# A change to a kernel

A Trainium2 kernel in raw Bass. Each change is traced through the code before it is run; then its result is given, and at the end why.

## The inputs

From the reference program:

~~~python
D_MODEL = 1024
BATCH = 1
SEQ = 256
DEPTH = 2
CHUNK = 64
N_A_LAYERS = DEPTH // 2
N_B_LAYERS = DEPTH - N_A_LAYERS
RWKV_HEAD = 64
RWKV_HEADS = D_MODEL // RWKV_HEAD
DECAY_LORA = 64
A_LORA = 64
GATE_LORA = 160
LNX_EPS = 64e-5
DA_HEAD_DIM = 64
DA_HEADS = D_MODEL // (2 * DA_HEAD_DIM)
DA_V_DIM = 2 * DA_HEAD_DIM
ROPE_DIM = DA_HEAD_DIM // 4
ROPE_THETA = 500000.0
Q_BLOCK = 128
SUBLN_EPS = 1e-5
D_FF = ((8 * D_MODEL + 3 * 256 - 1) // (3 * 256)) * 256
NORM_EPS = 1e-6
DEPTH_2 = 1
GRID_W = 64
CTX_LEN = 256
HG_DIM = 128
HG_WIDTH = D_MODEL // 2
HG_HEADS = HG_WIDTH // HG_DIM
MLP_WIDTH = D_MODEL - HG_WIDTH
MLP_HEADS = 4
MLP_DIM = MLP_WIDTH // MLP_HEADS
MLP_CHUNK = 128
SCAN_CHUNK = 32
MIX_WIDTH = HG_WIDTH + MLP_WIDTH
PROJ_WIDTH = 5 * HG_WIDTH + 2 * MLP_WIDTH
D_FF_2 = 2816
CONV_W = 3
EPS = 1e-6
_drawn_inputs = setup_inputs
def setup_inputs(seed=0):
    out = dict(first_inputs(seed))
    for name, value in second_inputs(seed + 1).items():
        if name != "x":
            out[name + "_2"] = value
    return out
def setup_inputs(seed=0):
    import zlib
    import numpy as np
    out = dict(_drawn_inputs(seed))
    spreads = {}
    factors = {'rw_w1': 3.411,
     'rw_w2': 3.428,
     'rw_lnx_w': 4.044,
     'kv_g': 3.62,
     'k_norm_g': 5.536,
     'da_q_norm_g': 5.339,
     'da_lam_q2': 3.422,
     'da_subln_g': 5.789,
     'ctx_2': 8.0,
     'c_ctx_2': 8.0,
     'b_ada_2': 3.47,
     'norm_mix_2': 2.689,
     'norm_ffn_2': 2.844,
     'hg_norm_2': 6.037,
     'sgu_norm_g_2': 4.995,
     'sgu_norm_b_2': 8.0,
     'b_spatial_2': 5.621,
     'conv_b_2': 8.0}
    for name, (base, spread) in spreads.items():
        noise = np.random.default_rng([zlib.crc32(name.encode()), seed]).standard_normal(out[name].shape)
        drawn = base * np.exp(spread * noise) if base else spread * noise
        out[name] = __import__('jax').numpy.asarray(drawn.astype(out[name].dtype))
    for name, factor in factors.items():
        out[name] = (out[name] * factor).astype(out[name].dtype)
    return out
~~~

## The kernel

This version passes the check below. Parts that the changes do not touch are left out, as marked.

~~~python
import concourse.bass as bass
from concourse import mybir
from contextlib import ExitStack
import math
import numpy as np
F32 = mybir.dt.float32
F32R = mybir.dt.float32r
I32 = mybir.dt.int32
ALU = mybir.AluOpType
ACT = mybir.ActivationFunctionType
AXX = mybir.AxisListType.X
P = 128
D = 1024
KT = D // P
S = 256
TT = S // P
CH = 64
FF = 2816
FT = FF // P
# ... lines 20 to 22 left out
DECAY_SCALE = math.exp(-0.5)
LAM_INIT = 0.8 - 0.6 * math.exp(-0.3 * 1)
# ... lines 25 to 33 stand in the diff
        ("norm_ffn", 8), ("norm_final", 8), ("k_norm", 1), ("q_norm", 1), ("subln", 1), ("hg_norm", 4),
        ("conv_b", FT), ("conv_w", 9 * FT), ("b_ada", 48), ("c", 16)]
# ... lines 36 to 38 left out
def offsets(table):
    at, out = 0, {}
    for name, n in table:
        out[name] = (at, n)
        at += n
    return out, at
# ... lines 45 to 47 left out
W_AT, N_WIDE = offsets([("lora1", 1), ("lora2", 1), ("k", 2), ("r", 2), ("v", 2), ("o", 2), ("gu0", 11), ("kv", 4), ("aq", 2),
                        ("awo", 2), ("gu1", 11), ("ada", 12), ("in", 7), ("mo", 2), ("gu2", 11)])
IN_ORDER = (0, 1, 3, 2, 4, 5, 6)
IN_TOKENS = (3, 6)
# ... lines 52 to 66 stand in the diff
    wide("av", 2, "kv", 2)
    wide("ctx", 3, "in")
# ... lines 69 to 83 stand in the diff
        sbuf_at = [(nc.sbuf_base + 63) // 64 * 64]
        def sb(name, shape, dt=F32):
            place_of[name] = sbuf_at[0]
            sbuf_at[0] += (math.prod(shape[1:]) * 4 + 63) // 64 * 64
            return nc.alloc_sbuf_tensor_at(name, shape, dt, offset=place_of[name])
        def rounded(name, of, shape):
            return nc.alloc_sbuf_tensor_at(name, shape, F32R, offset=place_of[of])
        sems = {}
        def sem(name):
# ... lines 93 to 100 stand in the diff
        buf = [sb(f"buf{i}", [P, KT, S]) for i in range(12)]
# ... lines 102 to 108 stand in the diff
            return col[:, COL_AT[name][0] + i:COL_AT[name][0] + i + n]
        def const(name, i=0, n=P):
            return con[:, CON_AT[name][0] + i:CON_AT[name][0] + i + n]
        def flat(t):
            return t[:, :, :].rearrange("p a b -> p (a b)")
        def piece(t, j):
            return flat(t)[:, 512 * j:512 * (j + 1)]
# ... lines 116 to 123 left out
        def place(key):
            b = len(order) % NBANK
            jobs[key] = (b, uses[b])
            uses[b] += 1
            order.append(key)
# ... lines 129 to 159 left out
        for cb in range(KT):
# ... lines 161 to 195 left out
        place(("norm", 1))
        for c in range(11):
            plan_gu(0, c)
# ... lines 199 to 207 stand in the diff
        for j in range(4):
            place(("aksum", j))
        plan_tokens("av", 0, [("av", 0), ("av", 1)])
# ... lines 211 to 213 left out
        plan_tokens("av", 1, [("av", 2), ("av", 3)])
        for j in range(4):
            place(("aqrot", j))
        for h in range(8):
            place(("s", h, 0))
            place(("s", h, 1))
            if h % 2 == 0 and h < 6:
                plan_tokens("ctx", h // 2, [("ctx", h // 2, 0), ("ctx", h // 2, 1)])
# ... lines 222 to 272 left out
        place(("norm", 7))
        full = [sem(f"bank_full{b}") for b in range(NBANK)]
        free = [sem(f"bank_free{b}") for b in range(NBANK)]
        slot_full = [sem(f"slot_full{r}") for r in range(RING)]
        def bank_of(key):
            return banks[jobs[key][0]]
        def wait_full(eng, key):
            b, use = jobs[key]
            eng.wait_ge(full[b], use + 1)
# ... lines 282 to 284 left out
        def wait_unit(eng, u):
            end = unit_end[u]
            if end[0] == "unit_used":
# ... lines 288 to 311 stand in the diff
            def go(self, ins):
                self.n += 1
                ins.then_inc(self.sem, 1)
            def settle(self):
                self.eng.wait_ge(self.sem, self.n)
            def step(self, ins):
                self.go(ins)
                self.settle()
# ... lines 320 to 341 left out
        ROWS_X, GRID = S // 64, 64
# ... lines 343 to 348 stand in the diff
        v_t, y_t = buf[7], buf[3]
# ... lines 350 to 390 left out
        ada = tiny[:, 0:96].rearrange("p (e c) -> p e c", c=2)
# ... lines 392 to 405 left out
        ISS = CH ** -0.5
# ... lines 407 to 429 stand in the diff
                sp.wait_ge(sem("out_done"), 16 * KT)
            @block.tensor
            def _(pe):
                mm = nc.tensor.matmul
# ... lines 434 to 438 left out
                def close(ins, key):
                    ins.then_inc(full[jobs[key][0]], 1)
                def arrived(stage, i, half):
                    u = UNIT_NO[(stage, i, half)]
                    pe.wait_ge(sem("unit_low"), u + 1)
                    return unit_views(u)[1:]
# ... lines 445 to 453 left out
                def norm(n):
# ... lines 455 to 500 left out
                def down_proj(n):
                    for cb in range(KT):
                        bank = open_bank(("dn", n, cb))
                        for half in range(2):
                            w = arrived(f"dn{n}", cb, half)
                            for k in range(FT // 2):
                                f = FT // 2 * half + k
                                if cb == 0:
                                    pe.wait_ge(sem("act_ready"), FT * n + f + 1)
                                last = split_mm(bank[:, 0:S], [z[:, k, :] for z in w], (act_low(f), act_high(f)), f == 0, f == FT - 1)
                            if half:
                                close(last, ("dn", n, cb))
# ... lines 513 to 515 left out
                norm(0)
                wl0, wl1 = arrived("lora1", 0, 0), arrived("lora1", 0, 1)
                for i, (c0, m, src) in enumerate([(0, 64, 0), (64, 64, 1), (128, 128, 2), (256, 32, 2)]):
                    bank = open_bank(("l1", i))
                    for kt in range(KT):
                        wait_part(f"mix{src}", kt)
# ... lines 522 to 544 stand in the diff
                project("r", "mix4")
                for c in range(2):
                    tokens("v", c, [("v", 2 * c), ("v", 2 * c + 1)], "mix5", c == 0)
                for name, src in (("bt", b_t), ("kt", k_t)):
                    pe.wait_ge(sem("tilde_ready"), 2 if name == "bt" else 3)
                    for j in range(2):
                        bank = open_bank((name, j))
                        for i in range(4):
                            last = nc.tensor.transpose(bank[:, i * P:(i + 1) * P], src[:, 4 * j + i, 0:P], ident)
                        close(last, (name, j))
                pe.wait_ge(sem("tilde_ready"), 4)
                for pair in PAIRS:
# ... lines 557 to 586 left out
                    for l in range(1, LEV):
                        for g in pair:
# ... lines 589 to 592 left out
                            for j in range(4):
                                s_ = slice(j * P, (j + 1) * P)
                                last = mm(bank[:, s_], nm[:, s_], xt[:, s_], start=True, stop=True)
                            close(last, ("y", g, l))
                        for g in pair:
# ... lines 598 to 604 left out
                            for j in range(4):
                                s_ = slice(j * P, (j + 1) * P)
                                last = mm(bank[:, s_], x[:, s_], y[:, s_], start=True, stop=True)
                            close(last, ("dxt", g, l))
                        if l < LEV - 1:
                            for g in pair:
                                nm, x, xt, y = (work[:, g % 2, i, :] for i in range(4))
                                bank = open_bank(("dx", g, l))
                                for j in range(4):
                                    s_ = slice(j * P, (j + 1) * P)
                                    last = mm(bank[:, s_], y[:, s_], x[:, s_], start=True, stop=True)
                                close(last, ("dx", g, l))
                    for what in ("q0", "sa0", "st", "q1", "sa1", "yt"):
                        for g in pair:
# ... lines 619 to 650 left out
                            else:
                                for hd in range(2):
                                    o = hd * CH
                                    for c in range(2):
                                        dst = bank[o:o + CH, c * P:(c + 1) * P]
                                        mm(dst, (sa0, sa1)[c][:, o:o + CH], sc[:, 2 * c + hd, P:2 * P], start=True, stop=False)
                                        last = mm(dst, v_tokf[:, c, g * P + o:g * P + o + CH], sc[:, 2 * c + hd, 3 * P:4 * P],
                                                  start=False, stop=c == 0)
                                        if c:
                                            last = mm(dst, st[:, o:o + CH], r_t[:, g, P:S], start=False, stop=True)
                            close(last, key)
# ... lines 662 to 664 left out
                sums_over("yvar", const("head_sum"), y_sq, lambda j: pe.wait_ge(sem("y_sq"), j + 1))
# ... lines 666 to 672 stand in the diff
                            last = mm(bank[:, 2 * i + which:2 * i + which + 1], ada_acc(c)[:, which, i * P:(i + 1) * P], one_col,
                                      start=True, stop=True)
                    close(last, ("ada", c))
                for c in range(11):
                    gate_up(0, c)
# ... lines 678 to 686 stand in the diff
                sums_over("aksum", const("head_sum"), k_sq, lambda j: pe.wait_ge(sem("head_sq"), 1))
                tokens("av", 0, [("av", 0), ("av", 1)], "hkv", False)
                sums_over("akrot", const("rope_swap"), ak_t, lambda j: pe.wait_ge(sem("head_normed"), 1))
                sums_over("aqsum", const("head_sum"), q_sq, lambda j: pe.wait_ge(sem("head_sq"), 2))
                tokens("av", 1, [("av", 2), ("av", 3)], "hkv", False)
                sums_over("aqrot", const("rope_swap"), aq_t, lambda j: pe.wait_ge(sem("head_normed"), 2))
                def values(h):
# ... lines 694 to 698 left out
                    close(last, ("pt", h))
# ... lines 700 to 704 left out
                for i in range(4):
                    wait_freed(pe, ("av", i))
# ... lines 707 to 811 left out
                for j in range(2):
                    pe.wait_ge(sem("go_sq"), j + 1)
                    bank = open_bank(("gsum", j))
                    close(mm(bank[:, :], const("ones"), o_sq[:, 2 * j:2 * j + 2, :].rearrange("p a b -> p (a b)"), start=True, stop=True),
                          ("gsum", j))
                project("mo", "mix")
                norm(6)
# ... lines 819 to 821 left out
                norm(7)
            @block.scalar
            def _(eng):
# ... lines 825 to 827 left out
                def release(ins, key):
                    ins.then_inc(free[jobs[key][0]], 1)
# ... lines 830 to 843 stand in the diff
                        act_(piece(high_of(name), j), piece(value_of(name), j), ACT.Copy).then_inc(sem("part_high"), 1)
                def norm(n, src):
                    act_(flat(NORM_SQ[n]), flat(src), ACT.Square).then_inc(sem("norm_sq"), 1)
                    wait_freed(eng, ("norm", n))
# ... lines 848 to 853 left out
                def tokens_out(stage, c, keys, dst):
                    ahead(stage, c, 0)
# ... lines 856 to 859 left out
                def rsqrt_piece(key, dst, n, eps):
                    wait_full(eng, key)
                    ins = act_(dst, bank_of(key)[:, :], ACT.Ln, scale=1.0 / n, bias=eps)
# ... lines 863 to 865 left out
                def gate_high(n, f):
                    eng.wait_ge(sem("act_raw"), FT * n + f + 1)
                    act_(act_high(f), act_value(f), ACT.Copy).then_inc(sem("act_high"), 1)
                def ffn(n, between=lambda c: None):
                    for f in range(FT):
                        key = ("gu", n, f)
                        wait_full(eng, key)
                        if f >= 4:
                            eng.wait_ge(sem("act_raw"), FT * n + f - 3)
# ... lines 875 to 877 left out
                        if f % 2:
                            between(f // 2)
                def down(n):
                    for cb in range(KT):
                        for half in range(2):
                            ahead(f"dn{n}", cb, half)
                    for cb in range(KT):
                        wait_freed(eng, ("dn", n, cb))
                eng.dma_start(resid[:, :, :], x_t).then_inc(sem("x_in"), 16)
# ... lines 887 to 895 stand in the diff
                    m, f = [(64, ACT.Tanh), (64, ACT.Copy), (128, ACT.Sigmoid), (32, ACT.Sigmoid)][i]
                    wait_full(eng, ("l1", i))
                    release(act_(lora[0:m, i, :], bank_of(("l1", i))[0:m, 0:S], f), ("l1", i))
                lora_in(0)
                lora_in(1)
# ... lines 901 to 907 stand in the diff
                    key = ("l2", cb)
                    wait_full(eng, key)
                    own.go(act_(w_t[:, cb, :], bank_of(key)[:, 0:S], ACT.Sigmoid, bias=pcol("w0", cb)))
                    release(act_(a_t[:, cb, :], bank_of(key)[:, S:2 * S], ACT.Sigmoid, bias=pcol("a0", cb)), key)
                proj_out("k", k_t)
                eng.wait_ge(sem("kk_ready"), 1)
                act_(flat(buf[1]), flat(kk_t), ACT.Square).then_inc(sem("kk_sq"), 1)
                parts("mix5")
                for j in range(4):
                    wait_full(eng, ("r", j))
                    if j == 0:
                        for i in range(4):
                            wait_full(eng, ("l2g", i))
                    release(act_(piece(r_t, j), bank_of(("r", j))[:, :], ACT.Copy), ("r", j))
                    ahead("r", j // 2, j % 2)
                    if j == 0:
                        eng.wait_ge(sem("kk_floor"), 4)
                        act_(flat(buf[1]), flat(buf[1]), ACT.Sqrt).then_inc(sem("kk_root"), 1)
                tokens_out("v", 0, [("v", 0), ("v", 1)], lambda t: v_tokf[:, t, 0:512])
                eng.wait_ge(sem("cum_ready"), 1)
                act_(flat(w_t), flat(w_t), ACT.Exp, scale=-DECAY_SCALE).then_inc(sem("decay_a"), 1)
# ... lines 929 to 941 left out
                for pair in PAIRS:
# ... lines 943 to 947 left out
                    for what in ("q0", "sa0", "q1", "sa1", "yt"):
                        for g in pair:
                            key = (what, g)
                            wait_full(eng, key)
                            if what == "yt":
                                dst, src = y_t[:, g, :], bank_of(key)[:, 0:S]
                            else:
                                i = {"q0": 0, "sa0": 1, "q1": 3}.get(what)
                                dst = work[:, g % 2, 3, 0:P] if i is None else work[:, g % 2, 0, i * P:(i + 1) * P]
                                src = bank_of(key)[:, 0:P]
# ... lines 958 to 970 left out
                norm(1, resid)
                parts("ffn0")
                eng.dma_start(ctx_r[:, :, :], ctx_t).then_inc(sem("ctx_in"), 16)
# ... lines 974 to 979 stand in the diff
                norm(3, resid)
# ... lines 981 to 985 left out
                act_(flat(k_sq), flat(ak_t), ACT.Square).then_inc(sem("head_sq"), 1)
# ... lines 987 to 991 left out
                act_(flat(q_sq), flat(aq_t), ACT.Square).then_inc(sem("head_sq"), 1)
                tokens_out("av", 0, [("av", 0), ("av", 1)], lambda t: av_tok[:, t, 0:512])
# ... lines 994 to 1024 left out
                def context_gates(c):
                    if c == 1:
                        for d in range(2):
                            for t in range(TT):
                                wait_freed(eng, ("ctx", d, t))
# ... lines 1030 to 1139 left out
            def _(pool):
# ... lines 1141 to 1145 left out
                for pair in PAIRS:
                    for l in range(LEV):
                        for g in pair:
# ... lines 1149 to 1154 left out
                            elif l == 1:
                                wait_full(pool, ("nt", g))
                                pool.wait_ge(sem("x_ready"), g + 1)
                            else:
# ... lines 1159 to 1164 stand in the diff
                    b = 1 << l
                    pool.wait_ge(sem("wgt_exp"), 2 * l + 2)
# ... lines 1167 to 1169 left out
                    own.step(add(sl, sl, pr[:, :, b - 1:b].to_broadcast([P, n, b]), ALU.add))
                    own.go(add(pr, pr, pl[:, :, b - 1:b].to_broadcast([P, n, b]), ALU.add))
                    pl, pr = halves(pre_t, 1, b)
                    sl, sr = halves(suf_t, 1, b)
                    own.step(add(pr, pr, sl[:, :, 0:1].to_broadcast([P, n, b]), ALU.add))
                    add(sl, sl, sr[:, :, 0:1].to_broadcast([P, n, b]), ALU.add).then_inc(sem("sums_ready"), 1)
# ... lines 1176 to 1180 left out
            def _(eng):
# ... lines 1182 to 1184 left out
                def release(ins, key):
                    ins.then_inc(free[jobs[key][0]], 1)
                def split_to(n):
                    while done[0] < min(n, len(UNITS)):
                        u = done[0]
                        eng.wait_ge(sem("unit_high"), u + 1)
                        raw, low, hi = unit_views(u)
# ... lines 1192 to 1198 stand in the diff
                def lows(name):
                    for j in range(4):
                        low_piece(name, j)
                def emit(ins, kt):
                    if kt % 2:
                        ins.then_inc(sem("part_raw"), 1)
                    else:
                        own.go(ins)
                def norm_root(n):
                    wait_full(eng, ("norm", n))
                    release(v.tensor_scalar(rstd[:, :], bank_of(("norm", n))[:, 0:S], 1.0 / D, NORM_EPS, ALU.mult, ALU.add), ("norm", n))
                    eng.wait_ge(sem("norm_root"), n + 1)
                    own.step(v.reciprocal(rstd[:, :], rstd[:, :]))
                def norm_apply(src, name, gain_col):
# ... lines 1213 to 1222 left out
                def down_resid(n, add):
# ... lines 1224 to 1229 left out
                    for cb in range(KT):
                        wait_freed(eng, ("dn", n, cb))
                def plain_add(cb, bank):
                    return v.tensor_tensor(resid[:, cb, :], resid[:, cb, :], bank, ALU.add)
                def gated(n, f, cols):
                    key = ("gu", n, f)
                    eng.wait_ge(sem("gate"), FT * n + f + 1)
                    v.tensor_tensor(act_value(f), gate_tmp(f), bank_of(key)[:, cols], ALU.mult).then_inc(sem("act_raw"), 1)
                def act_low_part(n, f):
                    key = ("gu", n, f)
                    eng.wait_ge(sem("act_high"), FT * n + f + 1)
                    v.tensor_tensor(act_low(f), act_value(f), act_high(f).bitcast(F32), ALU.subtract).then_inc(sem("act_ready"), 1)
                    eng.sem_inc(free[jobs[key][0]], 1)
                def ffn(n, gname, between=lambda c: None):
# ... lines 1244 to 1246 left out
                    for f in range(FT):
                        ahead(f"gu{n}", f // 2, f % 2)
# ... lines 1249 to 1256 stand in the diff
                for ap, value in ((one_col, 1.0), (eps_norm, NORM_EPS), (eps_lnx, LNX_EPS), (eps_sub, SUBLN_EPS)):
                    own.go(v.memset(ap, value))
                own.go(v.tensor_scalar(one_minus_ka, pcol("k_a", 0, 8), -1.0, 1.0, ALU.mult, ALU.add))
# ... lines 1260 to 1262 left out
                own.settle()
                own.go(v.tensor_tensor(hh_t[:, :, 1:S], h_t[:, :, 0:S - 1], h_t[:, :, 1:S], ALU.subtract))
                own.step(v.tensor_scalar(hh_t[:, :, 0:1], h_t[:, :, 0:1], -1.0, None, ALU.mult))
                def mix(m):
                    if m >= 2:
                        wait_full(eng, last_mix[m - 2])
                    for kt in range(KT):
# ... lines 1270 to 1283 stand in the diff
                for j in range(4):
                    key = ("l2g", j)
                    wait_full(eng, key)
                    release(v.tensor_copy(piece(g_t, j), bank_of(key)[:, :]), key)
                for cb in range(KT):
                    wait_freed(eng, ("l2", cb))
                eng.wait_ge(sem("scan_mask"), 1)
                own.step(v.tensor_tensor_scan(cum_t, grow_t, flat(w_t), 0.0, ALU.mult, ALU.add))
# ... lines 1292 to 1300 left out
                v.tensor_tensor(flat(w_t), cum_t, flat(w_t), ALU.subtract).then_inc(sem("cum_ready"), 1)
# ... lines 1302 to 1308 left out
                for kt in range(KT):
                    ins = v.tensor_scalar(kk_t[:, kt, :], k_t[:, kt, :], pcol("k_k", kt), None, ALU.mult)
                    own.go(ins) if kt < KT - 1 else ins.then_inc(sem("kk_ready"), 1)
# ... lines 1312 to 1324 left out
                v.tensor_tensor(flat(kk_t), flat(kk_t), flat(buf[1]), ALU.mult).then_inc(sem("kk_unit"), 1)
# ... lines 1326 to 1341 left out
                v.scalar_tensor_tensor(flat(kk_t), flat(kk_t), -1.0, flat(w_t), ALU.mult, ALU.mult).then_inc(sem("tilde_ready"), 1)
                eng.wait_ge(sem("decay_bk"), 1)
                v.tensor_tensor(flat(b_t), flat(b_t), cum_t, ALU.mult).then_inc(sem("tilde_ready"), 1)
                eng.wait_ge(sem("bonus_in"), 8)
                v.tensor_tensor(flat(k_t), flat(k_t), cum_t, ALU.mult).then_inc(sem("tilde_ready"), 1)
                ahead("v", 1, 0)
                eng.wait_ge(sem("decay_r"), 1)
                v.tensor_tensor(flat(r_t), flat(r_t), grow_t, ALU.mult).then_inc(sem("tilde_ready"), 1)
# ... lines 1350 to 1352 left out
                for pair in PAIRS:
# ... lines 1354 to 1360 left out
                    for g in pair:
                        nm, x, xt, y = (work[:, g % 2, i, :].rearrange("p (j n) -> p j n", j=4) for i in range(4))
                        eng.wait_ge(sem(f"nm_ready{g % 2}"), LEV * (g // 2) + 1)
                        v.tensor_tensor(x, nm, spread(ident, [P, 4, P]), ALU.add).then_inc(sem("x_ready"), 1)
# ... lines 1365 to 1401 left out
                for j in range(4):
# ... lines 1403 to 1406 left out
                    own.settle()
                    for kt in two:
                        own.go(v.scalar_tensor_tensor(y_t[:, kt, :], y_t[:, kt, :], pcol("lnx_b", kt), a_t[:, kt, :], ALU.add, ALU.add))
                    own.settle()
                    v.tensor_tensor(piece(y_t, j), piece(y_t, j), piece(g_t, j), ALU.mult).then_inc(sem("part_raw"), 1)
                    if j:
# ... lines 1413 to 1441 stand in the diff
                    n = 2 if c < 4 else 1
                    release(v.tensor_tensor(ada[:, 4 * c:4 * c + 4, 0:n], bank_of(key)[:, 0:8].rearrange("p (e c) -> p e c", c=2)[:, :, 0:n],
                                            pcol("b_ada", 4 * c, 4).unsqueeze(2).to_broadcast([P, 4, n]), ALU.add), key)
                def gain_of(i, which, part, g):
                    own.step(v.scalar_tensor_tensor(gain[:, 8 * i:8 * i + 8].unsqueeze(2), ada[:, 8 * part:8 * part + 8, which:which + 1], 1.0,
                                                    pcol(g, 0, 8).unsqueeze(2), ALU.add, ALU.mult))
                def modulated(src, name, i, which, part):
                    for kt in range(KT):
                        own.go(v.scalar_tensor_tensor(value_of(name)[:, kt, :], src[:, kt, :], gain[:, 8 * i + kt:8 * i + kt + 1], rstd[:, :],
                                                      ALU.mult, ALU.mult))
                    for kt in range(KT):
                        if kt == 0:
# ... lines 1454 to 1472 stand in the diff
                norm_root(3)
# ... lines 1474 to 1480 left out
                v.tensor_reduce(lam_t, lam_tmp, AXX, ALU.add).then_inc(sem("lam_in"), 1)
# ... lines 1482 to 1491 left out
                def rope(i):
# ... lines 1493 to 1501 left out
                    v.tensor_tensor(flat(z), flat(z), flat(turn_t), ALU.add).then_inc(sem("roped"), 1)
# ... lines 1503 to 1543 left out
                for h in range(8):
# ... lines 1545 to 1547 left out
                    if h % 2 == 0 and h < 6:
                        ahead("ctx", h // 2, 0)
                    if h >= 2:
                        attend_out(h - 2)
                    if h % 2 == 0 and h < 6:
                        ahead("ctx", h // 2, 1)
# ... lines 1554 to 1556 left out
                for j in range(4):
# ... lines 1558 to 1560 left out
                    if j:
# ... lines 1562 to 1568 stand in the diff
                                wait_freed(eng, ("ctx", d, t))
                                wait_full(eng, ("ctx", 2, t))
                        v.scalar_tensor_tensor(c_log, cf, -1.0, cf, ALU.mult, ALU.max).then_inc(sem("gate_abs"), 1)
                    if c == 2:
                        eng.wait_ge(sem("gate_log1p"), 1)
                        eng.wait_ge(sem("gate_k"), 1)
                        v.scalar_tensor_tensor(cf, cf, 0.0, c_log, ALU.min, ALU.subtract).then_inc(sem("ctx_log"), 1)
                    if c == 6:
                        for d in range(2):
                            for t in range(TT):
                                wait_freed(eng, ("csum", d, t))
                        v.tensor_tensor(ck, ck, cf, ALU.mult).then_inc(sem("ctx_k"), 1)
                ffn(1, "g_ffn1", side1)
# ... lines 1582 to 1605 left out
                v.tensor_tensor(qd_t[:, 0:4, :], k_x[:, 0:4, :], k_x[:, 4:8, :], ALU.add).then_inc(sem("diag_ready"), 1)
                q_v = lambda b: q_x.rearrange("p h (n r b) -> p (h n) r b", r=2, b=b)
                def level_weights(l):
                    b = 1 << l
                    eng.wait_ge(sem("wgt_exp"), 2 * l + 2)
                    for d in range(2):
# ... lines 1612 to 1615 left out
                        ins = v.tensor_tensor(wr, wr, right, ALU.mult)
                        own.go(ins) if d == 0 else ins.then_inc(sem("wgt_ready"), 1)
# ... lines 1618 to 1660 left out
                v.tensor_scalar(bna[:, :, 1:2], bna[:, :, 1:2], NORM_EPS, None, ALU.add).then_inc(sem("vv_var"), 1)
# ... lines 1662 to 1669 left out
                v.tensor_tensor(vv_x, vv_x, spread(prow("sgu_b"), [P, TT, 512]), ALU.add).then_inc(sem("vv_ready"), 1)
                for j in range(2):
                    key = ("z", j)
                    wait_full(eng, key)
                    for i in range(2):
                        h = 2 * j + i
                        dst = mix_t[:, HG + h, :].rearrange("p (t n) -> p t n", t=TT)
                        ins = v.tensor_tensor(dst, bank_of(key)[:, i * S:(i + 1) * S].rearrange("p (t n) -> p t n", t=TT),
# ... lines 1678 to 1692 left out
                for j in range(4):
# ... lines 1694 to 1696 left out
                    for i in range(2):
                        kt = 2 * j + i
                        ins = v.scalar_tensor_tensor(resid[:, kt, :], bank_of(key)[:, i * S:(i + 1) * S], ada[:, 16 + kt, 0:1], resid[:, kt, :],
# ... lines 1700 to 1706 left out
                for f in range(FT):
                    ahead("gu2", f // 2, f % 2)
                    acc = gate_tmp(f).rearrange("p (r c) -> p r c", c=GRID)
                    eng.wait_ge(sem("grid_in"), f + 1)
                    for n, (i, j) in enumerate(TAPS):
# ... lines 1712 to 1715 left out
                        else:
                            ins = v.scalar_tensor_tensor(acc, view, tap, acc, ALU.mult, ALU.add)
                            own.step(ins) if n < 8 else ins.then_inc(sem("conv_done"), 1)
# ... lines 1719 to 1741 left out
    rope, half = CH // 4, CH // 8
# ... lines 1743 to 1772 left out
def layout(x):
    g = {k: np.asarray(v) for k, v in x.items()}
    lora1 = np.zeros((1, P, CHUNK), np.float32)
    l1 = np.concatenate([g["rw_w1"][0], g["rw_a1"][0], g["rw_g1"][0]], 1)
    lora1[0, :, 0:KT * 288] = l1.reshape(KT, P, 288).transpose(1, 0, 2).reshape(P, -1)
    lora2 = np.zeros((1, P, 4, D), np.float32)
    lora2[0, 0:64, 0], lora2[0, 0:64, 1] = g["rw_w2"][0], g["rw_a2"][0]
    lora2[0, :, 2], lora2[0, 0:32, 3] = g["rw_g2"][0][0:P], g["rw_g2"][0][P:]
    wide = [lora1, lora2.reshape(1, P, CHUNK)]
# ... lines 1782 to 1785 left out
    down = [down_chunks(g["ffn_w_down"][0]), down_chunks(g["ffn_w_down"][1]), down_chunks(g["w_down_2"][0])]
# ... lines 1787 to 1814 left out
~~~

## The check

Each version is built for the chip and then run in the instruction-level simulator with its race detector on. The run must end, and the outputs must be finite and agree with the reference within bounds. A version can fail by a data race, a semaphore race, a deadlock, NaN or inf, wrong values, a read of memory that it has not written, or a refusal by the build. The simulator fills memory that was never written with NaN and refuses most reads of bytes that still belong to an earlier tile. The race detector takes semaphore waits and drains, with what follows from them, as order. Queue order serves between TensorE's matmuls and transposes, except in the row-tile case below; on another engine it does not order a compute instruction's write after an earlier compute instruction's read, whatever the distance. It also counts as data races, when nothing orders them, two engines on one PSUM bank and 32-partition quadrant, reads included; two matmuls from different row tiles of one tiling mode into one bank and quadrant; and two Pool instructions in which different Q7 cores both read or both write the same 16 partitions, the cores being counted from each operand's start partition. A wait on an engine's compute instruction covers its earlier compute instructions. Most reads of SBUF or PSUM bytes last written under another tensor's name are refused, padding included.

## Change 1, to the kernel above

~~~diff
--- before.py
+++ after.py
@@ -25,9 +25,10 @@
 NORM_EPS = 1e-6
 LNX_EPS = 64e-5
 SUBLN_EPS = 1e-5
-RING = 3
 CHUNK = KT * 512
 HALF = CHUNK // 2
+RING = 5
+HIGHS = 3
 NBANK = 8
 COLS = [("g_mix0", 8), ("g_mix1", 8), ("g_ffn0", 8), ("g_ffn1", 8), ("mu", 48), ("w0", 8), ("a0", 8),
         ("k_k", 8), ("k_a", 8), ("r_k", 8), ("lnx_w", 8), ("lnx_b", 8), ("kv_g", 8), ("norm_mix", 8),
@@ -52,15 +53,11 @@
 def stream():
     out = []
     def wide(stage, n, name=None, first=0):
-        out.extend((stage, i, "wide", W_AT[name or stage][0] + first + i) for i in range(n))
+        out.extend((stage, i, half, "wide", W_AT[name or stage][0] + first + i) for i in range(n) for half in range(2))
     def down(n):
-        out.extend((f"dn{n}", i, "down", KT * n + i) for i in range(KT))
-    for stage, n in (("lora1", 1), ("lora2", 1), ("k", 2), ("r", 2), ("v", 2), ("o", 2)):
+        out.extend((f"dn{n}", i, half, "down", KT * n + i) for i in range(KT) for half in range(2))
+    for stage, n in (("lora1", 1), ("k", 2), ("r", 2), ("v", 2), ("o", 2), ("gu0", 11)):
         wide(stage, n)
-    for i in range(12):
-        if i < 11:
-            out.append(("gu0", i, "wide", W_AT["gu0"][0] + i))
-        out.append(("ada", i, "wide", W_AT["ada"][0] + i))
     down(0)
     wide("ak", 2, "kv")
     wide("aq", 2)
@@ -69,15 +66,22 @@
     wide("awo", 2)
     wide("gu1", 11)
     down(1)
-    out.extend(("in", i, "wide", W_AT["in"][0] + c) for i, c in enumerate(IN_ORDER))
+    out.extend(("in", i, half, "wide", W_AT["in"][0] + c) for i, c in enumerate(IN_ORDER) for half in range(2))
     wide("mo", 2)
     wide("gu2", 11)
     down(2)
     return out
-CHUNKS = stream()
-CHUNK_NO = {(stage, i): n for n, (stage, i, _, _) in enumerate(CHUNKS)}
-UNITS = [(n, half) for n, c in enumerate(CHUNKS) if c[0] not in ("lora2", "ada") for half in range(2)]
-UNIT_NO = {(CHUNKS[n][0], CHUNKS[n][1], half): u for u, (n, half) in enumerate(UNITS)}
+UNITS = stream()
+UNIT_NO = {unit[:3]: u for u, unit in enumerate(UNITS)}
+N_ADA = W_AT["ada"][1]
+def unit_shape(stage, i):
+    if stage == "lora1":
+        return KT // 2, 288
+    if stage[:2] == "dn":
+        return FT // 2, P
+    if stage in ("v", "av", "ctx") or (stage == "in" and i in IN_TOKENS):
+        return KT // 2, 512
+    return KT, S
 def build(nc, wide, down, x_t, ctx_t, cols, cons, rows, w_sp, out):
     with ExitStack() as ctx:
         place_of = {}
@@ -93,8 +97,8 @@
             if name not in sems:
                 sems[name] = ctx.enter_context(nc.semaphore(name))
             return sems[name]
-        ring = sb("ring", [P, RING, CHUNK])
-        high = sb("high", [P, 2, HALF], F32R)
+        ring = sb("ring", [P, RING, HALF])
+        high = sb("high", [P, HIGHS, HALF], F32R)
         resid = sb("resid", [P, KT, S])
         col = sb("col", [P, NCOL])
         con = sb("con", [P, NCON])
@@ -102,7 +106,7 @@
         rstd = sb("rstd", [P, S])
         tiny = sb("tiny", [P, 640])
         work = sb("work", [P, 2, 4, 512])
-        ring_r = rounded("ring_r", "ring", [P, RING, CHUNK])
+        ring_r = rounded("ring_r", "ring", [P, RING, HALF])
         part = [rounded(f"part{i}", f"buf{i}", [P, KT, S]) for i in range(12)]
         banks = [ctx.enter_context(nc.psum_tensor(f"bank{i}", [P, 512], F32)) for i in range(NBANK)]
         def pcol(name, i=0, n=1):
@@ -199,9 +203,9 @@
             if c >= 1:
                 place(("ada", c - 1))
         place(("ada", 10))
+        place(("ada", 11))
         place(("norm", 2))
         plan_down(0)
-        place(("ada", 11))
         place(("norm", 3))
         plan_proj("ak")
         plan_proj("aq")
@@ -288,24 +292,11 @@
                 eng.wait_ge(sem("unit_used"), end[1])
             else:
                 wait_full(eng, end)
-        def wait_slot(eng, n):
-            eng.wait_ge(slot_full[n % RING], 16 * (n // RING + 1))
-        KT_HALVES = ("lora1", "v", "av", "ctx")
+        def wait_slot(eng, u):
+            eng.wait_ge(slot_full[u % RING], 16 * (u // RING + 1))
         def unit_views(u):
-            n, half = UNITS[u]
-            stage, i = CHUNKS[n][:2]
-            hi = high[:, u % 2, :]
-            if stage == "lora1":
-                w, n_cols = 4 * 288, 288
-            elif stage[:2] == "dn":
-                w, n_cols = FT // 2 * P, P
-            elif stage in KT_HALVES or (stage == "in" and i in IN_TOKENS):
-                w, n_cols = HALF, 512
-            else:
-                slots = [t[:, n % RING, :].rearrange("p (k n) -> p k n", k=KT)[:, :, S * half:S * (half + 1)] for t in (ring, ring_r)]
-                return *slots, hi.rearrange("p (k n) -> p k n", k=KT)
-            slots = [t[:, n % RING, w * half:w * (half + 1)] for t in (ring, ring_r)] + [hi[:, 0:w]]
-            return [t.rearrange("p (k n) -> p k n", n=n_cols) for t in slots]
+            k, n = unit_shape(*UNITS[u][:2])
+            return [t[:, 0:k * n].rearrange("p (k n) -> p k n", n=n) for t in (ring[:, u % RING], ring_r[:, u % RING], high[:, u % HIGHS])]
         class Lane:
             def __init__(self, eng, name):
                 self.eng, self.sem, self.n = eng, sem(name), 0
@@ -343,6 +334,7 @@
         h_t, hh_t = buf[0], buf[1]
         k_t, r_t, a_t, w_t, g_t, v_tok = buf[4], buf[5], buf[6], buf[7], buf[8], buf[9]
         lora = buf[5]
+        lora_out = [buf[9], buf[4]]
         kk_t, b_t = buf[0], buf[1]
         grow_t, cum_t = (work[:, i, :, :].rearrange("p a b -> p (a b)") for i in range(2))
         bk_tok = flat(buf[2])
@@ -407,23 +399,21 @@
         HG_SCALE = float(P) ** -0.5
         def ada_acc(c):
             return work[:, c % 2, 0:2, :]
+        def ada_w(half):
+            return buf[9 + half][:, :, :].rearrange("p (k a) n -> p k (a n)", k=KT // 2)
         with nc.Block() as block:
             @block.sync
             def _(sp):
                 sp.dma_start(con[:, :], cons).then_inc(sem("con_in"), 16)
-                for n, (stage, i, which, at) in enumerate(CHUNKS):
-                    if n >= RING:
-                        before, k = CHUNKS[n - RING][:2]
-                        if before == "ada":
-                            sp.wait_ge(sem("ada_read"), k + 1)
-                        elif before == "lora2":
-                            wait_full(sp, ("l2g", 3))
-                        else:
-                            wait_unit(sp, UNIT_NO[(before, k, 1)])
-                    if which == "wide":
-                        sp.dma_start(ring[:, n % RING, :], wide[at]).then_inc(slot_full[n % RING], 16)
+                for u, (stage, i, half, which, at) in enumerate(UNITS):
+                    if u >= RING:
+                        wait_unit(sp, u - RING)
+                    k, n = unit_shape(stage, i)
+                    if n == S:
+                        src = wide[at].rearrange("p (k n) -> p k n", k=KT)[:, :, n * half:n * (half + 1)]
                     else:
-                        sp.dma_start(ring[:, n % RING, 0:FT * P], down[at]).then_inc(slot_full[n % RING], 16)
+                        src = (wide if which == "wide" else down)[at][:, k * n * half:k * n * (half + 1)].rearrange("p (k n) -> p k n", n=n)
+                    sp.dma_start(unit_views(u)[0], src).then_inc(slot_full[u % RING], 16)
                 for t in range(KT):
                     sp.wait_ge(sem("out_ready"), t + 1)
                     sp.dma_start(out[:, t, :], resid[:, t, :]).then_inc(sem("out_done"), 16)
@@ -522,23 +512,22 @@
                         w = (wl0, wl1)[kt // 4]
                         last = split_mm(bank[0:m, 0:S], [z[:, kt % 4, c0:c0 + m] for z in w], tile_of(f"mix{src}", kt), kt == 0, kt == KT - 1)
                     close(last, ("l1", i))
-                n = CHUNK_NO[("lora2", 0)]
-                wait_slot(pe, n)
-                w = ring[:, n % RING, :].rearrange("p (k n) -> p k n", k=4)
+                w = [lora_out[i // 2][:, 4 * (i % 2):4 * (i % 2) + 4, :].rearrange("p a b -> p (a b)") for i in range(4)]
+                pe.wait_ge(sem("lora2_in"), 32)
                 wait_freed(pe, ("l1", 0))
                 wait_freed(pe, ("l1", 1))
                 for cb in range(KT):
                     bank = open_bank(("l2", cb))
-                    mm(bank[:, 0:S], w[0:64, 0, cb * P:(cb + 1) * P], lora[0:64, 0, :], start=True, stop=True)
-                    close(mm(bank[:, S:2 * S], w[0:64, 1, cb * P:(cb + 1) * P], lora[0:64, 1, :], start=True, stop=True), ("l2", cb))
+                    mm(bank[:, 0:S], w[0][0:64, cb * P:(cb + 1) * P], lora[0:64, 0, :], start=True, stop=True)
+                    close(mm(bank[:, S:2 * S], w[1][0:64, cb * P:(cb + 1) * P], lora[0:64, 1, :], start=True, stop=True), ("l2", cb))
                 wait_freed(pe, ("l1", 2))
                 wait_freed(pe, ("l1", 3))
                 for j in range(4):
                     bank = open_bank(("l2g", j))
                     for half in range(2):
                         cb = 2 * j + half
-                        mm(bank[:, half * S:(half + 1) * S], w[:, 2, cb * P:(cb + 1) * P], lora[:, 2, :], start=True, stop=False)
-                        last = mm(bank[:, half * S:(half + 1) * S], w[0:32, 3, cb * P:(cb + 1) * P], lora[0:32, 3, :], start=False, stop=True)
+                        mm(bank[:, half * S:(half + 1) * S], w[2][:, cb * P:(cb + 1) * P], lora[:, 2, :], start=True, stop=False)
+                        last = mm(bank[:, half * S:(half + 1) * S], w[3][0:32, cb * P:(cb + 1) * P], lora[0:32, 3, :], start=False, stop=True)
                     close(last, ("l2g", j))
                 project("k", "mix3")
                 sums_over("kksum", const("head_sum"), buf[1], lambda j: pe.wait_ge(sem("kk_sq"), 1))
@@ -666,7 +655,7 @@
                 project("o", "y")
                 norm(1)
                 def ada_sum(c):
-                    pe.wait_ge(sem("ada_read"), c + 1)
+                    pe.wait_ge(sem("ada_read"), 2 * c + 2)
                     bank = open_bank(("ada", c))
                     for i in range(4):
                         for which in range(2 if c < 4 else 1):
@@ -678,9 +667,9 @@
                     if c >= 1:
                         ada_sum(c - 1)
                 ada_sum(10)
+                ada_sum(11)
                 norm(2)
                 down_proj(0)
-                ada_sum(11)
                 norm(3)
                 project("ak", "hkv")
                 project("aq", "hq")
@@ -830,14 +819,14 @@
                 def split_to(n):
                     while done[0] < min(n, len(UNITS)):
                         u = done[0]
-                        wait_slot(eng, UNITS[u][0])
-                        if u >= 2:
-                            wait_unit(eng, u - 2)
+                        wait_slot(eng, u)
+                        if u >= HIGHS:
+                            wait_unit(eng, u - HIGHS)
                         raw, _, hi = unit_views(u)
                         act_(hi, raw, ACT.Copy).then_inc(sem("unit_high"), 1)
                         done[0] += 1
                 def ahead(stage, i, half):
-                    split_to(UNIT_NO[(stage, i, half)] + 3)
+                    split_to(UNIT_NO[(stage, i, half)] + HIGHS + 1)
                 def parts(name):
                     for j in range(4):
                         eng.wait_ge(sem("part_raw"), part_value(name, j))
@@ -887,9 +876,12 @@
                 eng.dma_start(col[:, :], cols).then_inc(sem("col_in"), 16)
                 eng.dma_start(prow("lam"), rows[0:1, 1536:NROW].partition_broadcast(P)).then_inc(sem("lam_rows_in"), 16)
                 eng.wait_ge(sem("x_in"), 16)
+                lora2 = [wide[W_AT["lora2"][0]][:, HALF * i:HALF * (i + 1)] for i in range(2)]
+                eng.dma_start(flat(lora_out[0]), lora2[0]).then_inc(sem("lora2_in"), 16)
                 norm(0, resid)
+                eng.dma_start(flat(lora_out[1]), lora2[1]).then_inc(sem("lora2_in"), 16)
                 eng.wait_ge(sem("col_in"), 16)
-                split_to(2)
+                split_to(HIGHS)
                 parts("mix0")
                 parts("mix1")
                 def lora_in(i):
@@ -901,7 +893,7 @@
                 parts("mix2")
                 lora_in(2)
                 lora_in(3)
-                split_to(4)
+                split_to(HIGHS + 2)
                 parts("mix3")
                 parts("mix4")
                 for cb in range(KT):
@@ -974,6 +966,7 @@
                 act_(silu_c, pcol("c", 0, 16).rearrange("p (k c) -> p k c", c=2), ACT.Silu).then_inc(sem("silu_c"), 1)
                 ffn(0)
                 eng.wait_ge(sem("ctx_in"), 16)
+                eng.wait_ge(sem("ada_read"), 2 * N_ADA)
                 norm(2, ctx_r)
                 parts("hc")
                 down(0)
@@ -1159,6 +1152,13 @@
                                 wait_full(pool, ("y", g, l - 1))
                             nc.gpsimd.tensor_tensor(nm, scores[g % 2][:, :, 0:P], spread(const("right_left", l * P), [P, 4, P]),
                                                     ALU.mult).then_inc(sem(f"nm_ready{g % 2}"), 1)
+                wait_full(pool, ("norm", 1))
+                for n in range(2 * N_ADA):
+                    c, half = n // 2, n % 2
+                    if c >= 1:
+                        pool.wait_ge(sem("ada_read"), n - 1)
+                    pool.dma_start(ada_w(half), wide[W_AT["ada"][0] + c][:, HALF * half:HALF * (half + 1)].rearrange("p (k n) -> p k n", n=512))\
+                        .then_inc(sem(f"ada_in{half}"), 16)
                 add = nc.gpsimd.tensor_tensor
                 pool.wait_ge(sem("sums_ready"), 1)
                 for l in range(LEV + 1):
@@ -1192,7 +1192,7 @@
                         v.tensor_tensor(low, raw, hi.bitcast(F32), ALU.subtract).then_inc(sem("unit_low"), 1)
                         done[0] += 1
                 def ahead(stage, i, half):
-                    split_to(UNIT_NO[(stage, i, half)] + 3)
+                    split_to(UNIT_NO[(stage, i, half)] + HIGHS + 1)
                 def low_piece(name, j):
                     eng.wait_ge(sem("part_high"), part_value(name, j))
                     v.tensor_tensor(piece(low_of(name), j), piece(value_of(name), j), piece(high_of(name), j).bitcast(F32), ALU.subtract).then_inc(sem("part_low"), 1)
@@ -1249,8 +1249,7 @@
                         gated(n, f, slice(S, 2 * S))
                         if f >= 1:
                             act_low_part(n, f - 1)
-                        if f % 2:
-                            between(f // 2)
+                        between(f)
                     act_low_part(n, FT - 1)
                 eng.wait_ge(sem("col_in"), 16)
                 eng.wait_ge(sem("con_in"), 16)
@@ -1270,14 +1269,14 @@
                         emit(v.scalar_tensor_tensor(value_of(f"mix{m}")[:, kt, :], hh_t[:, kt, :], pcol("mu", 8 * mix_of[m] + kt), h_t[:, kt, :],
                                                     ALU.mult, ALU.add), kt)
                 mix(0)
-                split_to(2)
+                split_to(HIGHS)
                 mix(1)
                 lows("mix0")
                 lows("mix1")
                 mix(2)
                 lows("mix2")
                 mix(3)
-                split_to(4)
+                split_to(HIGHS + 2)
                 lows("mix3")
                 mix(4)
                 lows("mix4")
@@ -1413,29 +1412,29 @@
                         low_piece("y", j - 1)
                 low_piece("y", 3)
                 add_resid("o")
-                def modulation(c):
-                    n = CHUNK_NO[("ada", c)]
-                    wait_slot(eng, n)
-                    if c == 0:
+                def modulation(n):
+                    c, half = n // 2, n % 2
+                    eng.wait_ge(sem(f"ada_in{half}"), 16 * (c + 1))
+                    if n == 0:
                         eng.wait_ge(sem("silu_c"), 1)
-                    if c >= 2:
+                    if c >= 2 and not half:
                         wait_full(eng, ("ada", c - 2))
-                    w = ring[:, n % RING, :].rearrange("p (k n) -> p k n", k=KT)
                     acc = ada_acc(c)
                     both = range(2 if c < 4 else 1)
-                    for kt in range(KT):
+                    for k in range(KT // 2):
+                        kt = KT // 2 * half + k
                         for which in both:
                             s_ = silu_c[:, kt, which:which + 1]
                             if kt == 0:
-                                ins = v.tensor_scalar(acc[:, which, :], w[:, kt, :], s_, None, ALU.mult)
+                                ins = v.tensor_scalar(acc[:, which, :], ada_w(half)[:, k, :], s_, None, ALU.mult)
                             else:
-                                ins = v.scalar_tensor_tensor(acc[:, which, :], w[:, kt, :], s_, acc[:, which, :], ALU.mult, ALU.add)
-                            if kt == KT - 1 and which == both[-1]:
+                                ins = v.scalar_tensor_tensor(acc[:, which, :], ada_w(half)[:, k, :], s_, acc[:, which, :], ALU.mult, ALU.add)
+                            if k == KT // 2 - 1 and which == both[-1]:
                                 ins.then_inc(sem("ada_read"), 1)
+                                eng.wait_ge(sem("ada_read"), n + 1)
                             else:
                                 own.go(ins)
-                        if kt < KT - 1:
-                            own.settle()
+                        own.settle()
                 def modulation_out(c):
                     key = ("ada", c)
                     wait_full(eng, key)
@@ -1454,19 +1453,20 @@
                             own.settle()
                         emit(v.tensor_scalar(value_of(name)[:, kt, :], value_of(name)[:, kt, :], ada[:, 8 * part + kt, which:which + 1], None, ALU.add), kt)
                     lows(name)
-                def side0(c):
-                    modulation(c)
-                    if c >= 2:
-                        modulation_out(c - 2)
+                def side0(f):
+                    modulation(f)
+                    if f >= 20:
+                        modulation(f + 2)
+                    if f % 2 and f >= 5:
+                        modulation_out(f // 2 - 2)
                 ffn(0, "g_ffn0", side0)
                 modulation_out(9)
                 modulation_out(10)
-                modulation(11)
+                modulation_out(11)
                 gain_of(2, 1, 1, "norm_mix")
                 norm_root(2)
                 modulated(ctx_r, "hc", 2, 1, 0)
                 down_resid(0, plain_add)
-                modulation_out(11)
                 wait_freed(eng, ("ada", 11))
                 gain_of(0, 0, 1, "norm_mix")
                 gain_of(1, 0, 4, "norm_ffn")
@@ -1562,7 +1562,8 @@
                         low_piece("ao", j - 1)
                 low_piece("ao", 3)
                 add_resid("awo")
-                def side1(c):
+                def side1(f):
+                    c = f // 2 if f % 2 else -1
                     if c == 0:
                         for d in range(2):
                             for t in range(TT):
~~~

### Trace

1. The hunks in order, without judgement.
 - Constants: `RING` 3 to 5, new `HIGHS = 3`.
 - `stream()` emits half-chunk units. `lora2` and `ada` leave the stream. New `unit_shape`, `N_ADA`.
 - SBUF: `ring` becomes [P,5,2048], `high` [P,3,2048], and `ring_r` follows.
 - Bank plan: `("ada", 11)` moves before `("norm", 2)`.
 - `wait_slot` and `unit_views` are indexed by unit.
 - New views: `lora_out` over buf9/buf4, `ada_w` over buf9/buf10.
 - SP loop: one DMA per unit, waiting on unit u-5.
 - PE: lora2 weights come from `lora_out` behind `lora2_in`. `ada_sum` waits `2*c+2`, and `ada_sum(11)` moves.
 - Scalar: split depth changes, two lora2 DMAs are added, and there is a wait on `ada_read` 24 before `norm(2)`.
 - Pool: 24 ada DMAs with `ada_in0/1`.
 - Vector: split depth changes, `between(f)` runs at every f, `modulation(n)` works by half, and `side0`, the tail and `side1` are rewritten.

2. Space. Before: ring 3*16384 = 49152 bytes and high 2*8192 = 16384, sum 65536. After: 5*8192 = 40960 plus 3*8192 = 24576, sum 65536. There is no growth.

3. Unit shapes. lora1: 4*288 = 1152 columns per half. Down: 11*128 = 1408. Tokens: 4*512 = 2048. Others: 8*256 = 2048, taken with a strided source. Each fits 2048, and the offsets `k*n*half` give the halves that the removed views gave. `slot_full[u % 5]` reaches 16*(u//5+1). The DMA for u waits for the end of u-5, whose matmul followed that slot's low pass and so its earlier load. One load per slot is in flight.

4. Split depth. Can `ahead` block on itself? `split_to(U+4)` goes to unit U+3, which waits for the end of U. The old form went to U+2 and also waited for U. At the start, `split_to(3)` needs no end. `split_to(5)` takes units 3 and 4 and waits for units 0 and 1, both lora1, after `lora_in(3)` on Scalar. Units 3 and 4 have their own slots. This closes.

5. lora2. Half i holds rows 2i and 2i+1 of [4,1024]. `lora_out[i // 2]` with rows `4*(i%2)` onward gives 1024 columns of the right row. PE waits for `lora2_in` 32, the full total of two DMAs, so mixed increments do no harm. Is buf4 overwritten too soon? Scalar writes `k_t` after the k banks are full, and PE fills those after l2g. buf9 takes v after `wait_full(eng, ("l2g", i))` for i 0 to 3. The second DMA follows `wait_freed(eng, ("norm", 0))`. Which buffers `NORM_SQ[0]` and the mixes use is in left-out lines.

6. Ada loads. Pool first waits for `("norm", 1)`, behind the o projection and the residual adds. For c >= 1 it runs `pool.wait_ge(sem("ada_read"), n - 1)`. n=2 waits for 1, meaning modulation 0 is done with buf9. n=3 waits for 2. That count stands for the right reader only if modulations run in the order 0, 1, 2, and so on. Does Vector keep that order?

7. Vector order. `ffn` calls `between(f)` for f = 0..21, and `side0` reads:
 `modulation(f)`
 `if f >= 20: modulation(f + 2)`
 f=0 runs n=0, f=1 runs n=1, f=10 runs n=10, f=19 runs n=19. f=20 runs n=20 and then n=22. f=21 would run n=21 and then n=23. The order at the end is 20, 22, 21, 23.

8. Counts. Each modulation increments once, at `k == KT // 2 - 1 and which == both[-1]`. The next line is `eng.wait_ge(sem("ada_read"), n + 1)`. Through n=19 the count is 20. n=20 makes it 21 and waits for 21, which is met. Then n=22 begins.

9. Does n=22 reach its last instruction? c=11, half 0: it waits `ada_in0` >= 192. Pool issues DMA 20 at count >= 19, DMA 21 at >= 20 and DMA 22 at >= 21, all met, so ada_in0 reaches 12*16 = 192. It also waits for `("ada", 9)`. PE runs `ada_sum(9)` after `gate_up(0, 10)`, covering gu 20 and gu 21. Unit (gu0,10,1) was split by Vector's `ahead` at f=20. The bank of gu21 was last ada6's, eight placements earlier, and was released by `modulation_out(6)` at f=17. The bank of ada9 was gu16's, whose low part ran at f=17. `ada_sum(9)` needs count 20, which is met. So n=22 proceeds.

10. Its last instruction raises `ada_read` from 21 to 22. The wait then asks for n+1 = 23. The missing increment belongs to modulation 21, which is later on the same Vector queue. PE, Scalar and Pool only wait on this semaphore in the printed lines. No other engine supplies 23, so Vector stops at f=20 for good.

11. Consequences. Scalar needs `ada_read` 24 before `norm(2)` and never gets it. PE may pass `ada_sum(10)` at 22, but `ada_sum(11)` wants 24. `out_ready` never comes, so SP stays in its final loop.

12. Is there a race on the way? Pool passes `ada_read` >= 22 and issues DMA 23 into buf10, though modulation 21 has not read DMA 21's data there. Modulation 21 never executes, so no read conflicts. The two writes, 21 and 23, have no wait on `ada_in1` between them. The Trainium skill's DMA page says that the same queue does not order two DMAs. Vector did wait for DMA 22, issued later on that queue, and its increment released Pool, so only a detector that does not let that wait cover DMA 21 would report the pair. This is a possible earlier report.

13. Remaining places. `ada_acc(c)` for c=11 is work[:,1], free once ada 9 is full. The ada11 bank is planned and opened in the same new order. `side1` maps odd f to f//2 and even f to -1, matching the old calls.

14. Ranking. The wait for 23 at count 22 is certain on every schedule, and nothing can release it. The unordered pair of DMAs into buf10 comes shortly before the stall is noticed, but depends on how queue order of DMAs is counted. The forecast is a hang in modulation(22), with a data race as the lesser possibility.

Verdict before the run: it deadlocks (chance of passing: 2 in 100).

### Result

The version deadlocked.

~~~text
DeadlockException: Deadlock detected!
simulate(): machine quiescent with 6 timeline(s) still parked — deadlock:
  Core 0: DVE waits for an instruction of its own.
  Core 0: DVE is stuck at I-13300 (EventSemaphore, just before kernel.py:1192): ada_read (Sem136) is 22 and must be >= 23. DVE I-13314 (TensorScalarPtr, kernel.py:1431) would add 1, but comes 8 instructions after this wait, on the same engine; 1 more instruction would add to it.
  Core 0: PE is stuck at I-4014 (EventSemaphore, just before kernel.py:662): ada_read (Sem136) is 22 and must be >= 24. DVE I-13314 (TensorScalarPtr, kernel.py:1431) would add 1, but comes 8 instructions after I-13300, where DVE is stuck; 1 more instruction would add to it.
  Core 0: ACT is stuck at I-10762 (Activation, kernel.py:857): act_raw (Sem172) is 21 and must be >= 22. DVE I-13303 (TensorTensor, kernel.py:1237) would add 1, but comes 2 instructions after I-13300, where DVE is stuck; 44 more instructions would add to it.
  Core 0: SP is stuck at I-172 (DMACopy, kernel.py:416): unit_used (Sem122) is 2 and must be >= 3. PE I-4074 (Matmult, kernel.py:439) would add 1, but comes 47 instructions after I-4014, where PE is stuck; 30 more instructions would add to it.
  Core 0: PL is stuck at I-12042 (EventSemaphore, just before kernel.py:1170): sums_ready (Sem184) is 0 and must be >= 1. DVE I-14076 (TensorCopy, kernel.py:1600) would add 1, but comes 467 instructions after I-13300, where DVE is stuck; 8 more instructions would add to it.
~~~

## Trying a fix

Steps 7 to 10 found it: DVE's I-13300 is the `n + 1` wait of `modulation(22)`, at 22 of 23, because `side0` skips 21. The repair must run `modulation` in ascending order, the order that Pool's `n - 1` waits also assume. `side1` has no such slip.

~~~diff
--- before.py
+++ after.py
@@ -1455,7 +1455,9 @@
                     lows(name)
                 def side0(f):
-                    modulation(f)
-                    if f >= 20:
-                        modulation(f + 2)
+                    if f < 20:
+                        modulation(f)
+                    else:
+                        modulation(2 * f - 20)
+                        modulation(2 * f - 19)
                     if f % 2 and f >= 5:
                         modulation_out(f // 2 - 2)
~~~

The calls become 0 to 19, then 20 and 21 at f=20, then 22 and 23 at f=21. Pool's waits for 20, 21 and 22 are met in time, and DMA 23 now follows the reads of DMA 21's data. `("ada", 9)` needs `gate_up(0, 10)`, whose results exist by f=21, and `ada_read` ends at 24. The remaining risk is a second fault in the moved tail or in buffers named only in left-out lines, since the run never got there. Chance of passing: 85 in 100.

The patched version passed the check.

The run confirms that ascending calls remove the deadlock and that the check finds no second fault behind it; the patched version was not run on a chip. The patch cures the fault: it changes only the order of the last half-chunks and adds no wait. It gives up nothing of the change, which still runs two halves in each of the last two trips. The printed lines show no other place to mend.

## Why change 1 failed

The deciding rule is in the code: a wait for `n + 1` on a cumulative count is met only once `n + 1` items have raised it, and it shows that item n is done only if item n is always among the first `n + 1` to do so. Running the items in ascending order ensures both. Before the change, `side0(c)` ran the whole chunks in order, 11 came last, and no `modulation` waited for its own number.

A chip would hang too (not run): the Trainium skill's hang guide gives an unsatisfiable semaphore wait as a cause of hangs, and this one can never be met.

The trace in hindsight. The forecast of a hang was right. Steps 7, 8 and 10 decided it.

Step 11 is false in "SP stays in its final loop": SP is stuck at a `DMACopy` in the unit loop, with `unit_used` 2 against 3.

Step 9 is false in "was split by Vector's `ahead` at f=20": `split_to` of unit (gu0,9,0) plus 4 already reaches (gu0,10,1), so it was split by f=18.

The message reports no race for step 12's pair, DMAs 21 and 23 into buf10. The patched version orders them, since half 21 waits for `ada_in1` 176 before its increment lets Pool pass 22. Step 5 left `NORM_SQ` and the mix buffers to left-out lines.

To carry over. When a change uses one cumulative semaphore as "item n done", list the order in which the items are really issued, including the uneven last trips, and compare the count with each `n + 1` wait.
